# A change to a kernel

A Trainium2 kernel in raw Bass. Each change is traced through the code before it is run; then its result is given, and at the end why.

## The inputs

From the reference program:

~~~python
D_MODEL = 1024
BATCH = 1
SEQ = 256
DEPTH = 2
HEAD_DIM = 64
MEM_DIM = D_MODEL // 4
MEM_HEADS = MEM_DIM // HEAD_DIM
MEM_LEN = 256
FOX_DIM = D_MODEL - MEM_DIM
FOX_HEADS = FOX_DIM // HEAD_DIM
CONV_DIM = D_MODEL - MEM_DIM
CONV_WIDTH = 31
Q_BLOCK = 128
D_FF = ((8 * D_MODEL // 3 + 127) // 128) * 128
N_EXPERTS = 8
TOP_K = 2
EXPERT_FF = 7 * D_MODEL // 2
EXPERT_BLOCK = 128
N_FOX = (DEPTH + 1) // 2
N_CONV = DEPTH // 2
EPS = 1e-6
NEG_INF = -1e30
DEPTH_2 = 1
CHUNK = 64
N_DIFF_HEADS = 4
N_SB_HEADS = 8
DIFF_WIDTH = N_DIFF_HEADS * 2 * HEAD_DIM
SB_WIDTH = N_SB_HEADS * HEAD_DIM
MIX_WIDTH = DIFF_WIDTH + SB_WIDTH
IN_WIDTH = 3 * MIX_WIDTH
D_FF_2 = 4 * D_MODEL
ROPE_THETA = 10000.0
NORM_EPS = 1e-6
N_MOD = 6
_drawn_inputs = setup_inputs
def setup_inputs(seed=0):
    out = dict(first_inputs(seed))
    for name, value in second_inputs(seed + 1).items():
        if name != "x":
            out[name + "_2"] = value
    return out
def setup_inputs(seed=0):
    import zlib
    import numpy as np
    out = dict(_drawn_inputs(seed))
    spreads = {}
    factors = {'norm_mix': 3.631,
     'norm_mem': 8.0,
     'g_mq': 8.0,
     'g_mk': 8.0,
     'fox_g_q': 8.0,
     'fox_g_k': 7.895,
     'conv_b_in': 3.987,
     'conv_dw_b': 3.052,
     'conv_ln_g': 4.541,
     'conv_ln_b': 5.178,
     'ada_b_2': 3.416,
     'mix_norm_g_2': 8.0,
     'lambda_q1_2': 8.0,
     'lambda_k1_2': 8.0,
     'lambda_k2_2': 8.0,
     'diff_subln_g_2': 158.892,
     'ffn_norm_g_2': 18.603,
     'final_norm_g_2': 23.795}
    for name, (base, spread) in spreads.items():
        noise = np.random.default_rng([zlib.crc32(name.encode()), seed]).standard_normal(out[name].shape)
        drawn = base * np.exp(spread * noise) if base else spread * noise
        out[name] = __import__('jax').numpy.asarray(drawn.astype(out[name].dtype))
    for name, factor in factors.items():
        out[name] = (out[name] * factor).astype(out[name].dtype)
    return out
~~~

## The kernel

This version passes the check below. Parts that the changes do not touch are left out, as marked.

~~~python
from contextlib import ExitStack
import numpy as np
import concourse.bass as bass
from concourse import mybir
F32 = mybir.dt.float32
F32R = mybir.dt.float32r
I32 = mybir.dt.int32
U32 = mybir.dt.uint32
ALU = mybir.AluOpType
ACT = mybir.ActivationFunctionType
AX_X = mybir.AxisListType.X
P = 128
D = 1024
KT = D // P
T = 256
TT = T // P
HD = 64
FOX_HEADS = 12
MEM_HEADS = 4
FOX = FOX_HEADS * HD
# ... lines 21 to 23 left out
TAPS = 31
PAD = TAPS - 1
DIAG_RING = 8
SHARED = 20
PE_CONV = [(3, tap) for tap in range(SHARED)] + [(c, tap) for c in (4, 5) for tap in range(TAPS)]
# ... lines 29 to 52 left out
RAW = 6
SPL = 3
C_ID, C_HEAD, C_ONES = 0, P, 2 * P
C_EPS = 3 * P
C_ROT = C_EPS + 1
# ... lines 58 to 132 left out
UNITS_A = (["mk0", "mv0", "mq0"] + [f"{w}{j}" for w in ("fq", "fk", "fv") for j in range(3)]
# ... lines 134 to 137 left out
UNITS = UNITS_A + UNITS_B
# ... lines 139 to 143 left out
POS0 = len([name for name in UNITS_A if name in POS])
MOE_ORDER = [(name[0], int(name[1:]), half) for name in ffn_order(MOE_CH, ("g", "u"), "d") for half in range(2)]
MOE_UNITS = len(MOE_ORDER)
assert MOE_UNITS % RAW == 0 and MOE_UNITS % SPL == 0
MOE_USES = {6: ["T0", "T2", "T4", "T6", "G1"], 7: ["T1", "T3", "T5", "G0"]}
# ... lines 149 to 155 stand in the diff
        if not own_drain:
            self.drains[bank] += 1
        if not own_signal:
            self.fills[bank] += 1
def build(nc, x_dram, mem_dram, c_dram, cst_dram, cols_dram, main_dram, moe_dram, out):
    ctx = ExitStack()
    with ctx:
        def sb(name, shape, dt=F32):
            return ctx.enter_context(nc.sbuf_tensor(name, shape, dt))
        sems = {}
        def sem(name):
            if name not in sems:
                sems[name] = ctx.enter_context(nc.semaphore(name))
            return sems[name]
# ... lines 170 to 172 left out
        xh = sb("xh", [P, KT, T], F32R)
        xl = sb("xl", [P, KT, T], F32R)
# ... lines 175 to 178 left out
        sqz = sb("sqz", [P, 2048])
# ... lines 180 to 190 left out
        gq8 = sb("gq8", [P, 3])
# ... lines 192 to 199 left out
        plan_f = sb("plan_f", [P, 16, 16])
# ... lines 201 to 216 left out
        def cc(at, n=P):
            return cst[:, at:at + n]
        ident, headones, ones, rot = cc(C_ID), cc(C_HEAD), cc(C_ONES), cc(C_ROT)
# ... lines 220 to 222 left out
        def view(at, a, b, base=None):
            return (big if base is None else base)[:, at:at + a * b].rearrange("p (a b) -> p a b", a=a)
        qT = view(0, 8, T)
        kz = view(2048, 16, T)
        vv = view(6144, TT, 1024)
        mem0 = view(0, KT, T)
# ... lines 229 to 247 left out
        sel = view(5120, TT, CAP)
        scat = big[:, 5376:5376 + T]
        last_sel = view(5632, TT, CAP)
# ... lines 251 to 258 stand in the diff
        logits = rn_mem[0:E, :]
        router_w = cols[:, V_RT:V_END].rearrange("p (k n) -> p k n", k=KT)
        sb_b = view(0, 4, 3 * P, sqz)
# ... lines 262 to 269 left out
        ps = ctx.enter_context(nc.psum_tensor("ps", [P, 8, 512], F32))
# ... lines 271 to 274 left out
        S = Sessions()
        def product(name, b):
            S.add(name, b, own_signal=True)
# ... lines 278 to 281 left out
        product("mv0", 1)
        S.add("qsum0", 4)
        S.add("foxf", 2)
        product("mq0", 3)
# ... lines 286 to 305 stand in the diff
            dict(kind="mem", head=h, q=q1[:, h // 2, :], k=mkz1[:, h, :],
                 v=[mv1[:, t, HD * h:HD * h + HD] for t in range(TT)], row=HD * (h % 2), m=HD, to=CT + h // 2)
            for h in range(MEM_HEADS)])
        diff_maps = add_maps([
            dict(kind="diff", head=m, q=qT[:, m // 2, :], k=kz[:, m, :],
                 v=[vv[:, t, P * (m // 2):P * (m // 2) + P] for t in range(TT)], row=0, m=P, to=m // 2)
# ... lines 312 to 335 stand in the diff
        for j in range(4):
            product(f"down0_{j}", 4 + j)
        product("mk1", 1)
        S.add("nsum3", 4)
        product("mv1", 2)
# ... lines 341 to 362 left out
        before_moe = list(S.drains)
# ... lines 364 to 391 left out
        for j in range(4):
            product(f"wo{j}", j)
        S.add("nsum6", 4)
        for c in range(FF2_CH):
            product(f"a{c}", c % 4)
        for j in range(4):
# ... lines 398 to 404 stand in the diff
                pe.wait_ge(sem(f"drained{b}"), k)
        def wait_filled(eng, name):
            b, k, _ = S.at[name]
            eng.wait_ge(sem(f"filled{b}"), k)
        def wait_drained(eng, name):
            b, _, k = S.at[name]
            eng.wait_ge(sem(f"drained{b}"), k + 1)
# ... lines 412 to 417 left out
        def wait_done(eng, name, nb=None):
            eng.wait_ge(sem("unit_done"), past_moe(POS[name] + 1, nb))
# ... lines 420 to 424 left out
        SPLIT_STREAM = {name: s for s, name in enumerate(("mem0", "x", "ffn0", "mem1", "mix1", "mix2", "ffn2"))}
# ... lines 426 to 429 left out
        POOL_TILES = {"mem0": 0, "x": 5, "ffn0": 0, "mem1": KT, "mix1": 0, "mix2": 0, "ffn2": 0}
        def wait_lo(eng, name, k=None):
            before = list(POOL_TILES)[:SPLIT_STREAM[name]]
            by_pool, mine = sum(POOL_TILES[b] for b in before), POOL_TILES[name]
            if mine and (k is None or k < mine):
                eng.wait_ge(sem("norm_lo_pool"), by_pool + (mine if k is None else k + 1))
            if mine < KT and (k is None or k >= mine):
                eng.wait_ge(sem("norm_lo_dve"), KT * len(before) - by_pool + (KT if k is None else k + 1) - mine)
        block = ctx.enter_context(nc.Block())
        @block.sync
        def _(sp):
            def load(n, nb=None):
                if n >= RAW:
                    before = UNITS[n - RAW]
                    if before not in POS:
                        sp.wait_ge(sem("ada_done"), int(before[3:]) + 1)
                    elif n >= U0 + RAW or n < U0:
                        sp.wait_ge(sem("lo_ready"), past_moe(POS[before] + 1, nb))
# ... lines 448 to 456 left out
            sp.dma_start(flat(mem0), mem_dram).then_inc(sem("ld_mem"), 16)
# ... lines 458 to 460 left out
            for n in range(1, U0):
                load(n)
                if n == NUMBER["u2"]:
                    sp.wait_ge(sem("upad_zeroed"), 1)
                    sp.dma_start(x_rows.rearrange("a p f -> p a f"),
                                 zeros.unsqueeze(1).broadcast_to([P, MAXBLK + 1, D])).then_inc(sem("rows_zeroed"), 16)
                    sp.dma_start(y_rows[E - 1:MAXBLK + 1, :, :].rearrange("a p f -> p a f"),
                                 zeros.unsqueeze(1).broadcast_to([P, MAXBLK + 2 - E, D])).then_inc(sem("rows_zeroed"), 16)
# ... lines 469 to 495 left out
            for half in range(2):
                k = KT // 2 * half
                wait_raw(sp, "final", k + KT // 2 - 1)
                sp.dma_start(out[:, T * k:T * (k + KT // 2)],
                             sqz[:, T * k:T * (k + KT // 2)]).then_inc(sem("stored"), 16)
            sp.wait_ge(sem("stored"), 32)
        @block.gpsimd
        def _(pool):
            def zero_keys(keys, name):
                pool.memset(keys[:, :, :], 0.0).then_inc(sem(name), 1)
            def subtract_hi(name, src=normed):
                for k in range(POOL_TILES[name]):
                    wait_hi(pool, name, k)
# ... lines 509 to 518 stand in the diff
                    pool.wait_ge(sem("att_rsum"), a + 1)
                    pool.tensor_scalar(att_p[:, a % 3, 0:w0], att_p[:, a % 3, 0:w0], rsum[:, a % 3, 0:1], None,
                                       ALU.mult).then_inc(sem("att_probs"), 1)
                    pool.tensor_scalar(att_p[:, a % 3, w0:w1], att_p[:, a % 3, w0:w1], rsum[:, a % 3, 1:2], None,
                                       ALU.mult).then_inc(sem("att_probs"), 1)
            normalise(fox_maps)
            pool.wait_ge(sem("att_pv"), len(fox_maps))
            pool.dma_start(big[:, 3328:3328 + KT * T], mem_dram).then_inc(sem("ld_mem1"), 16)
            pool.dma_start(c_row, c_dram.broadcast_to([P, D])).then_inc(sem("ld_c"), 16)
# ... lines 528 to 600 left out
        def _(act):
# ... lines 602 to 612 left out
            def split_after(name, nb=None):
                p = POS[name] + SPL
                if p >= len(SPLIT):
                    return
                if nb is None and p >= POS0:
                    wait_loaded(act, U0 + p - POS0)
                    wait_done(act, name)
                    act.activation(wh[:, p % SPL, :], raw[:, (U0 + p - POS0) % RAW, :],
                                   ACT.Copy).then_inc(sem("hi_ready"), 1)
                else:
                    split_hi(p, nb)
# ... lines 624 to 634 left out
            def norm_hi(name, src=normed):
                for k in range(KT):
                    wait_raw(act, name, k)
                    act.activation(xh[:, k, :], src[:, k, :], ACT.Copy).then_inc(sem("norm_hi"), 1)
# ... lines 639 to 648 left out
            def qk_sd(k):
                wait_filled(act, f"qsum{k}")
                if k >= 2:
                    wait_drained(act, QK_UNITS[k - 2])
                act.activation(att_p[:, k % 2, :], bank(f"qsum{k}"), ACT.Sqrt, scale=1.0 / HD,
                               bias=eps).then_inc(drained(f"qsum{k}"), 1)
            def values_out(name, dst, nb=None):
                wait_done(act, name, nb)
                act.activation(dst, bank(name).rearrange("p (a b) -> p a b", a=TT), ACT.Copy).then_inc(drained(name), 1)
# ... lines 658 to 673 left out
            wait_done(act, "mv0")
# ... lines 675 to 684 left out
            qk_square(1, "mq0")
            split_after("mq0")
            for j in range(6):
                name = UNITS_A[3 + j]
                qk_square(2 + j, name)
# ... lines 690 to 703 stand in the diff
                for i in range(n + PV_LAG + 1):
                    if before:
                        before(i)
                    if i < n:
                        a = a0 + i
                        w0, w1 = (P, 3 * P) if maps[a]["kind"] != "mem" else (T, 2 * T)
                        act.wait_ge(sem("att_max"), 2 * (a + 1))
                        for t, (lo, hi) in enumerate(((0, w0), (w0, w1))):
                            act.activation(att_p[:, a % 3, lo:hi], att_p[:, a % 3, lo:hi], ACT.Exp,
                                           bias=nmx[:, a % 3, t:t + 1],
                                           accum_out=ssum[:, a % 3, t:t + 1]).then_inc(sem("att_exp"), 1)
                    if 0 <= i - T_LAG < n:
                        a = a0 + i - T_LAG
                        w = 3 * P if maps[a]["kind"] != "mem" else 4 * P
                        wait_filled(act, f"pT{a}")
                        if a >= 2:
                            act.wait_ge(sem("att_pv"), a - 1)
                        act.activation(att_pT[:, a % 2, 0:w], bank(f"pT{a}")[:, 0:w],
                                       ACT.Copy).then_inc(drained(f"pT{a}"), 1)
                    if 0 <= i - PV_LAG - 1 < n and (i - PV_LAG - 1) % 2 == 1 and maps[a0]["kind"] != "diff":
                        g = (a0 + i - PV_LAG - 1) // 2
                        act.wait_ge(sem("att_pv"), 2 * (g + 1))
                        act.activation(xh[:, maps[2 * g]["to"], :], bank(f"pv{g}")[:, 0:T],
# ... lines 727 to 739 stand in the diff
            act.wait_ge(sem("ld_c"), 16)
            act.activation(c_row, c_row, ACT.Silu).then_inc(sem("c_ready"), 1)
            def hidden_hi(c, name):
# ... lines 743 to 798 left out
            def convolved(c):
                act.wait_ge(sem("tap_used"), taps_through(PE_CONV, c))
                act.activation(cacc[:, c, :], bank(f"conv{c}")[:, 0:T], ACT.Identity,
                               bias=cols[:, V_DWB + c:V_DWB + c + 1]).then_inc(drained(f"conv{c}"), 1)
            def meanwhile(i):
# ... lines 804 to 815 left out
            for c in range(CT):
                act.wait_ge(sem("ln_centred"), c + 1)
                act.activation(sqz[:, T * c:T * c + T], cacc[:, c, :], ACT.Square).then_inc(sem("ln_sq"), 1)
# ... lines 819 to 822 left out
            def conv_hi(c):
                act.wait_ge(sem("conv_silu"), c + 1)
                act.activation(xh[:, c, :], cacc[:, c, :], ACT.Copy).then_inc(sem("conv_hi"), 1)
# ... lines 826 to 857 left out
            with act.Fori(0, nb) as i:
                def split_next(j):
                    n, p = U0 + j + SPL, POS0 + j + SPL
                    act.wait_ge(sem(f"ring_loaded{n % RAW}"), i * (16 * MOE_UNITS // RAW) + 16 * (n // RAW + 1))
                    act.wait_ge(sem("unit_done"), i * MOE_UNITS + POS0 + j + 1)
                    act.activation(wh[:, p % SPL, :], raw[:, n % RAW, :], ACT.Copy).then_inc(sem("hi_ready"), 1)
                def turned_hi(c):
                    b, per, use = MOE_BANK[f"T{c}"]
                    act.wait_ge(sem(f"moe_filled{b}"), i * per + use + 1)
                    act.activation(ah[:, c % 2, :], ps[:, b, :], ACT.Copy).then_inc(sem("moe_hid_hi"), 1)
                for j, (kind, c, half) in enumerate(MOE_ORDER):
                    if kind == "g" and half == 1:
                        act.wait_ge(sem("unit_done"), i * MOE_UNITS + POS0 + j + 1)
                        act.activation(sg[:, c % 2, :], ps[:, 2 * (c % 2), :], ACT.Silu).then_inc(sem("moe_silu"), 1)
# ... lines 872 to 876 left out
                    if (kind, c) == ("d", MOE_CH - 2):
                        b, per, use = MOE_BANK[f"G{half}"]
                        act.wait_ge(sem(f"moe_filled{b}"), i * per + use + 1)
                        act.activation(four_of(xgh, half), ps[:, b, :], ACT.Copy).then_inc(sem("gather_hi"), 1)
# ... lines 881 to 903 left out
            act.wait_ge(sem("keys_zeroed"), 2)
# ... lines 905 to 919 left out
            act.wait_ge(sem("att_pv"), len(maps))
            for j in range(2):
                for g in range(2):
                    wait_drained(act, f"pv{diff_maps[0] // 2 + 2 * j + g}")
                act.activation(att_pT[:, j, :], pair_of(qT, j), ACT.Square).then_inc(sem("sub_sq"), 1)
            for g in range(SB_PAIRS + 1):
# ... lines 926 to 941 left out
                if g >= 1:
                    act.wait_ge(sem("sub_out"), g)
                    act.activation(xh[:, g - 1, :], qT[:, g - 1, :], ACT.Copy).then_inc(sem("sub_hi"), 1)
# ... lines 945 to 967 left out
        def _(pe):
            mm = nc.tensor.matmul
            pe.wait_ge(sem("ld_cst"), 16)
            def exact(out_, left, right, start, stop, **kw):
                (lh, ll), (rh, rl) = left, right
                mm(out_, lh, rh, start=start, stop=False, **kw)
                mm(out_, lh, rl, start=False, stop=False, **kw)
                return mm(out_, ll, rh, start=False, stop=stop, **kw)
            def weights(name, k, nb=None):
                pe.wait_ge(sem("lo_ready"), past_moe(POS[name] + 1, nb))
                s = POS[name] % SPL
                return [w[:, s, :].rearrange("p (k n) -> p k n", k=k) for w in (wh, wl)]
# ... lines 980 to 995 left out
            def by_channels(name, nb=None, ready=None):
                h, l = weights(name, KT, nb)
                claim(pe, name)
                steps = [(t, k) for k in range(KT) for t in range(2)] if ready else [(t, k) for t in range(2) for k in range(KT)]
                for t, k in steps:
                    if ready and t == 0:
                        ready(k)
                    c = slice(P * t, P * t + P)
                    ins = exact(bank(name)[:, T * t:T * t + T], (h[:, k, c], l[:, k, c]), (xh[:, k, :], xl[:, k, :]),
                                k == 0 and (t == 0 or not ready), k == KT - 1, skip_group_check=bool(ready))
                ins.then_inc(sem("unit_done"), 1)
            def arriving(stream):
                return lambda k: wait_lo(pe, stream, k)
            def by_tokens(name, nb=None):
                h, l = weights(name, KT, nb)
                claim(pe, name)
                for t in range(TT):
                    for k in range(KT):
                        c = slice(P * t, P * t + P)
                        ins = exact(bank(name)[:, T * t:T * t + T], (xh[:, k, c], xl[:, k, c]), (h[:, k, :], l[:, k, :]),
                                    k == 0, k == KT - 1)
                ins.then_inc(sem("unit_done"), 1)
# ... lines 1018 to 1025 left out
            def down(name, acc, c, last, count, nb=None):
# ... lines 1027 to 1038 left out
                ins.then_inc(sem("unit_done"), 1)
# ... lines 1040 to 1050 left out
            for j in range(6):
                by_channels(UNITS_A[3 + j])
                head_sum(1 + j)
                if j == 0:
# ... lines 1055 to 1061 left out
                    mm(cum[0:FOX_HEADS, P:T], lf[:, 1, :], tri, start=False, stop=True)
                    mm(cum[:, T:T + FOX_HEADS], tri, lf[:, 0, :], start=True, stop=True)
                    mm(cum[:, T + FOX_HEADS:T + 2 * FOX_HEADS], ones, lf[:, 0, :], start=True, stop=False)
                    mm(cum[:, T + FOX_HEADS:T + 2 * FOX_HEADS], tri, lf[:, 1, :], start=False,
                       stop=True).then_inc(filled("cum"), 1)
# ... lines 1067 to 1089 stand in the diff
                        order = (0, 2, 1, 3) if maps[a]["kind"] == "mem" else (0, 1, 2)
                        turn(f"pT{a}", [(P * c, att_p[:, a % 3, P * o:P * o + P]) for c, o in enumerate(order)])
# ... lines 1092 to 1097 stand in the diff
                        wait_drained(pe, f"pT{a}")
                        pT = att_pT[:, a % 2, :]
                        second = m["kind"] == "diff" and a % 2 == 1
                        last = m["kind"] != "diff" or a % 2 == 1
                        mm(o[:, 0:T], m["v"][0], pT[:, 0:T], start=not second, stop=False, skip_group_check=True)
                        if m["kind"] == "mem":
                            ins = mm(o[:, 0:T], m["v"][1], pT[:, T:2 * T], start=False, stop=last,
                                     skip_group_check=True)
                        else:
                            ins = mm(o[:, P:T], m["v"][1], pT[:, T:T + P], start=False, stop=last,
                                     skip_group_check=True)
# ... lines 1109 to 1124 stand in the diff
                if name[0] == "d":
                    down(name, "down0_", c, FF0_CH - 1, c + 1)
                else:
                    by_channels(name, ready=arriving("ffn0") if name == "g0" else None)
            by_channels("mk1", ready=arriving("mem1"))
# ... lines 1130 to 1137 left out
            def convolve(first, last):
                for n in range(first, last):
                    c, tap = PE_CONV[n]
                    if n == 0:
                        pe.wait_ge(sem("glu"), 3)
                    if tap == 0:
                        claim(pe, f"conv{c}")
                    pe.wait_ge(sem("diag_ready"), n + 1)
                    mm(bank(f"conv{c}")[:, 0:T], diag[:, n % DIAG_RING, :], upad[:, c, tap:tap + T], start=(tap == 0),
                       stop=(n + 1 == taps_through(PE_CONV, c))).then_inc(sem("tap_used"), 1)
            for name in ("mk1", "mv1", "mq1"):
                wait_drained(pe, name)
            attention(mem_maps, lambda i: convolve(len(PE_CONV) * i // MEM_STEPS, len(PE_CONV) * (i + 1) // MEM_STEPS))
            def co_part(name, k0, outs, rows=None):
                h, l = weights(name, 2)
                first, last = name == "co0", name == "co3"
                steps = [(o, k) for o in outs for k in range(2)] if rows is None else [(o, k) for k in rows for o in outs]
                for o, k in steps:
                    n = slice(P * o, P * o + P)
                    ins = exact(bank(f"co{o // 2}")[:, T * (o % 2):T * (o % 2) + T], (h[:, k, n], l[:, k, n]),
                                (xh[:, k0 + k, :], xl[:, k0 + k, :]), first and k == 0 and o % 2 == 0,
# ... lines 1159 to 1162 left out
            def lnvar(cs):
                for c in cs:
                    pe.wait_ge(sem("ln_sq"), c + 1)
                    ins = mm(bank("lnvar")[:, 0:T], ones, sqz[:, T * c:T * c + T], start=(c == 0), stop=(c == CT - 1),
                             skip_group_check=True)
# ... lines 1168 to 1176 left out
            for g in range(mem_maps[0] // 2, mem_maps[0] // 2 + 2):
                wait_drained(pe, f"pv{g}")
# ... lines 1179 to 1184 left out
            co_part("co0", CT, range(2, KT)).then_inc(sem("unit_done"), 1)
            for j in range(1, 4):
# ... lines 1187 to 1194 left out
                ins.then_inc(sem("unit_done"), 1)
            def norm_pair(k, j, src):
# ... lines 1197 to 1199 left out
                for c in (2 * j, 2 * j + 1):
                    ins = mm(bank(f"nsum{k}")[:, 0:T], ones, src[:, T * c:T * c + T], start=(c == 0), stop=(c == KT - 1),
                             skip_group_check=True)
                if j == KT // 2 - 1:
                    ins.then_inc(filled(f"nsum{k}"), 1)
            def router_pair(j):
# ... lines 1206 to 1209 left out
                for k in (2 * j, 2 * j + 1):
                    ins = mm(bank("router")[0:E, 0:T], router_w[:, k, :], hT[:, k, :], start=(k == 0), stop=(k == KT - 1),
                             skip_group_check=True)
# ... lines 1213 to 1242 left out
            mm(b[:, 2 * E:3 * E], ones, M[:, E:2 * E], start=False, stop=True,
               skip_group_check=True).then_inc(filled("mcum"), 1)
# ... lines 1245 to 1258 left out
            def tokens_of_earlier_blocks(psum, j):
                for c in range(2):
                    o = 2 * j + c
                    for t in range(TT):
                        at = T * c + P * t
                        mm(psum[:, at:at + P], y_kept[:, t, P * o:P * o + P], ident, start=(c == 0 and t == 0), stop=False,
                           skip_group_check=True)
            def scatter(psum, j):
                for c in range(2):
                    o = 2 * j + c
                    ins = mm(psum[:, T * c:T * c + T], y_tok[:, P * o:P * o + P], scat, start=False, stop=True,
                             skip_group_check=True)
# ... lines 1271 to 1273 left out
            with pe.Fori(0, nb) as i:
# ... lines 1275 to 1278 left out
                def spare(use):
                    b, per, at = MOE_BANK[use]
                    pe.wait_ge(sem(f"moe_drained{b}"), i * per + at + 1)
                    return ps[:, b, :], sem(f"moe_filled{b}")
# ... lines 1283 to 1285 left out
                def turned(c):
                    pe.wait_ge(sem("moe_prod"), i * MOE_CH + c + 1)
                    psum, done = spare(f"T{c}")
                    for f in range(4):
                        ins = pe.transpose(psum[:, P * f:P * f + P], sg[:, c % 2, P * f:P * f + P], ident)
                    ins.then_inc(done, 1)
# ... lines 1292 to 1323 left out
                    ins.then_inc(sem("unit_done"), 1)
# ... lines 1325 to 1370 left out
            for g in range(SB_PAIRS + 1):
                for i in pair(g):
# ... lines 1373 to 1377 left out
                    mm(x[:, T:T + P], sufx, m[:, T:T + P], start=True, stop=True,
                       skip_group_check=True).then_inc(filled(f"sbx{i}"), 1)
                for i in pair(g + 2):
                    sb_scores(i)
                for i in pair(g - 1):
# ... lines 1383 to 1388 left out
                    mm(o[:, P:T], v[1], sb_a[:, i % 2, T:T + P], start=False, stop=True,
                       skip_group_check=True).then_inc(sem("sb_pv"), 1)
# ... lines 1391 to 1404 left out
        def _(dve):
# ... lines 1406 to 1421 left out
            def split_after(name, nb=None):
                p = POS[name] + SPL
                if p >= len(SPLIT):
                    return
                if nb is None and p >= POS0:
                    dve.wait_ge(sem("hi_ready"), p + 1)
                    rest(wl[:, p % SPL, :], raw[:, (U0 + p - POS0) % RAW, :],
                         wh[:, p % SPL, :]).then_inc(sem("lo_ready"), 1)
                else:
                    split_lo(p, nb)
# ... lines 1432 to 1440 left out
            def norm_lo(name, src=normed):
                for k in range(POOL_TILES[name], KT):
                    wait_hi(dve, name, k)
                    rest(xl[:, k, :], src[:, k, :], xh[:, k, :]).then_inc(sem("norm_lo_dve"), 1)
            def norm_split(name, src, gain, scale, dst=normed):
                for k in range(KT + 2):
# ... lines 1447 to 1449 left out
                    if k >= 2:
                        wait_hi(dve, name, k - 2)
                        rest(xl[:, k - 2, :], dst[:, k - 2, :], xh[:, k - 2, :]).then_inc(sem("norm_lo_dve"), 1)
# ... lines 1453 to 1462 left out
            def qk_scale(name, outs):
                k = QK_UNITS.index(name)
                r = att_p[:, k % 2, :]
                wait_drained(dve, f"qsum{k}")
                link(V.reciprocal(r, r))
                heads = bank(name).rearrange("p (a b) -> p a b", a=2)
                r2 = r.rearrange("p (a b) -> p a b", a=2)
                for dst, lo, hi, gain in outs:
                    ins = stt(dst, heads[lo:hi, :, :], gain[lo:hi, :], r2[lo:hi, :, :], ALU.mult, ALU.mult)
                ins.then_inc(drained(name), 1)
# ... lines 1473 to 1482 left out
            V.tensor_tensor(lam[:, 1:2], lam[:, 4:5], headones[:, HD:HD + 1], ALU.mult).then_inc(sem("lam_prod"), 1)
# ... lines 1484 to 1492 left out
            dve.wait_ge(sem("keys_zeroed"), 1)
# ... lines 1494 to 1504 left out
            split_after("mq0")
            for j in range(6):
                split_after(UNITS_A[3 + j])
# ... lines 1508 to 1521 stand in the diff
            def attention(rng, meanwhile=None):
                n, a0 = len(rng), rng[0]
                for i in range(n + PV_LAG + 1):
                    if i < n:
                        a = a0 + i
                        m, s, p = maps[a], bank(f"sc{a}"), att_p[:, a % 3, :]
                        wait_filled(dve, f"sc{a}")
                        if a >= 3:
                            wait_filled(dve, f"pT{a - 3}")
# ... lines 1531 to 1551 left out
                    if 0 <= i - 1 < n:
                        a = a0 + i - 1
                        dve.wait_ge(sem("att_exp"), 2 * (a + 1))
                        ins = V.reciprocal(rsum[:, a % 3, :], ssum[:, a % 3, :])
                        if maps[a]["kind"] == "diff" and a % 2 == 1:
                            link(ins)
                            ins = V.tensor_scalar(rsum[:, a % 3, :], rsum[:, a % 3, :], lam[:, 6:7], None, ALU.mult)
                        ins.then_inc(sem("att_rsum"), 1)
                    if 0 <= i - PV_LAG - 1 < n and (i - PV_LAG - 1) % 2 == 1:
                        g = (a0 + i - PV_LAG - 1) // 2
                        o, to = bank(f"pv{g}")[:, 0:T], maps[2 * g]["to"]
                        if maps[a0]["kind"] == "diff":
                            dve.wait_ge(sem("att_pv"), 2 * (g + 1))
                            V.tensor_copy(qT[:, to, :], o).then_inc(drained(f"pv{g}"), 1)
                        else:
                            dve.wait_ge(sem("mix_hi"), g + 1)
                            rest(xl[:, to, :], o, xh[:, to, :]).then_inc(drained(f"pv{g}"), 1)
                    if meanwhile:
                        meanwhile(i)
            dve.wait_ge(sem("ld_cst_rest"), 16)
            attention(fox_maps, lambda i: [split_after(name) for name in FOX_SPLITS.get(i, ())])
            def residual(name, j):
# ... lines 1574 to 1584 stand in the diff
            def modulation(j):
                n = NUMBER[f"ada{j}"]
                wait_loaded(dve, n)
# ... lines 1588 to 1634 left out
            def convolve(first, last):
                for n in range(first, last):
                    c, tap = DVE_CONV[n]
                    w = col(V_TAP + CT * tap + c)
                    u = upad[:, c, tap:tap + T]
                    if tap == 0:
                        ins = V.tensor_scalar(cacc[:, c, :], u, w, col(V_DWB + c), ALU.mult, ALU.add)
                    else:
                        if c == 3 and tap == SHARED:
                            wait_drained(dve, "conv3")
                        else:
                            dve.wait_ge(sem("conv_tap"), tap_in_chunk_behind(DVE_CONV, n) + 1)
                        ins = stt(cacc[:, c, :], u, w, cacc[:, c, :], ALU.mult, ALU.add)
                    ins.then_inc(sem("conv_tap"), 1)
# ... lines 1649 to 1664 left out
            def meanwhile(i):
# ... lines 1666 to 1681 left out
            for c in range(CT):
                dve.wait_ge(sem("conv_hi"), c + 1)
                rest(xl[:, c, :], cacc[:, c, :], xh[:, c, :]).then_inc(sem("conv_lo"), 1)
# ... lines 1685 to 1719 left out
            V.tensor_scalar(plan_f[:, 4, 0:E], cnt, float(CAP), None, ALU.is_gt).then_inc(drained("mcum"), 1)
# ... lines 1721 to 1772 left out
            with dve.Fori(0, nb) as i:
# ... lines 1774 to 1781 left out
                for j, (kind, c, half) in enumerate(MOE_ORDER):
                    if (kind, half) == ("u", 1):
                        dve.wait_ge(sem("unit_done"), i * MOE_UNITS + POS0 + j + 1)
# ... lines 1785 to 1792 left out
                    if (kind, c) == ("d", MOE_CH - 2):
                        b = MOE_BANK[f"G{half}"][0]
                        dve.wait_ge(sem("gather_hi"), i * 2 + 2 + half + 1)
                        rest(four_of(xgl, half), ps[:, b, :], four_of(xgh, half)).then_inc(sem(f"moe_drained{b}"), 1)
# ... lines 1797 to 1808 left out
            dve.wait_ge(sem("keys_zeroed"), 2)
            def rope(j):
# ... lines 1811 to 1820 left out
                if j < 2:
                    V.tensor_tensor(qT[:, 2 * j:2 * j + 2, :], t1, t2, ALU.add).then_inc(sem("rope_done"), 1)
# ... lines 1823 to 1834 left out
            wait_filled(dve, f"pT{len(maps) - 1}")
# ... lines 1836 to 1842 left out
            def sub_rest(q):
                dve.wait_ge(sem("sub_hi"), q + 1)
                rest(xl[:, q, :], qT[:, q, :], xh[:, q, :]).then_inc(sem("sub_lo"), 1)
            def sb_rest(g):
                dve.wait_ge(sem("sb_hi"), g + 1)
                rest(xl[:, 4 + g, :], bank(f"sbo{g}")[:, 0:T], xh[:, 4 + g, :]).then_inc(drained(f"sbo{g}"), 1)
            for i in (*pair(0), *pair(1)):
                distance(i)
            for g in range(SB_PAIRS):
# ... lines 1852 to 1865 left out
                stt(qT[:, g, :], qT[:, g, :], lam[:, 7:8], r, ALU.mult, ALU.mult).then_inc(sem("sub_out"), 1)
# ... lines 1867 to 1913 left out
def units_by_columns(w):
    return w.reshape(KT, P, -1, T).transpose(2, 1, 0, 3).reshape(-1, P, UW)
def units_by_rows(w):
    return w.reshape(-1, 2, P, D).transpose(0, 2, 1, 3).reshape(-1, P, UW)
def main_units(A):
    fox, kv, win = A["fox_w_in"][0], A["w_mem_kv"], A["w_in_2"][0]
    by_name = {}
    def put(prefixes, units):
        per = len(units) // len(prefixes)
        for p, prefix in enumerate(prefixes):
            for j in range(per):
                by_name[f"{prefix}{j}"] = units[p * per + j]
    for layer in range(2):
# ... lines 1927 to 1933 stand in the diff
    put(("ci",), units_by_columns(A["conv_w_in"][0][:, :2 * CONV]))
    by_name["mq1"], = units_by_columns(A["conv_w_in"][0][:, 2 * CONV:])
    put(("ada",), units_by_rows(A["ada_w_2"][0].T))
    co = A["conv_w_out"][0]
# ... lines 1938 to 1946 left out
    for j, (kind, c, half) in enumerate(MOE_ORDER):
# ... lines 1948 to 1953 left out
def vector_columns(A):
    c = np.empty((P, V_END), np.float32)
    def put(at, v):
        v = v.reshape(-1, P).T
        c[:, at:at + v.shape[1]] = v
    def twin(at, first, second):
        put(at, np.concatenate([first.reshape(-1, HD), second.reshape(-1, HD)], 1))
    for at, name in ((V_MIX, "norm_mix"), (V_MEM, "norm_mem"), (V_FFN, "norm_ffn"), (V_CB, "conv_b_in"),
                     (V_DWB, "conv_dw_b"), (V_LNG, "conv_ln_g"), (V_LNB, "conv_ln_b"), (V_MIX2, "mix_norm_g_2"),
                     (V_FFN2, "ffn_norm_g_2"), (V_FIN2, "final_norm_g_2"), (V_SUB, "diff_subln_g_2"),
                     (V_ADA, "ada_b_2"), (V_TAP, "conv_dw")):
        put(at, A[name])
    for at, name in ((V_FGQ, "fox_g_q"), (V_FGK, "fox_g_k"), (V_GMQ, "g_mq"), (V_GMK, "g_mk")):
# ... lines 1967 to 1975 left out
def kernel(**inputs):
    import concourse.bacc as bacc
    from concourse.bass_utils import run_bass_kernel_spmd
    A = {name: np.asarray(a) for name, a in inputs.items()}
# ... lines 1980 to 1986 left out
        drams.append(nc.dram_tensor(name, a.shape, F32, kind="ExternalInput").ap())
# ... lines 1988 to 1992 left out
~~~

## The check

Each version is built for the chip and then run in the instruction-level simulator with its race detector on. The run must end, and the outputs must be finite and agree with the reference within bounds. A version can fail by a data race, a semaphore race, a deadlock, NaN or inf, wrong values, a read of memory that it has not written, or a refusal by the build. The simulator fills memory that was never written with NaN and refuses most reads of bytes that still belong to an earlier tile.

## Change 1, to the kernel above

~~~diff
--- before.py
+++ after.py
@@ -149,7 +149,7 @@
 MOE_BANK = {use: (b, len(uses), j) for b, uses in MOE_USES.items() for j, use in enumerate(uses)}
 class Sessions:
     def __init__(self):
-        self.fills, self.drains, self.at = [0] * 8, [0] * 8, {}
+        self.fills, self.drains, self.at = [0] * 10, [0] * 10, {}
     def add(self, name, bank, own_signal=False, own_drain=False):
         assert name not in self.at, name
         self.at[name] = (bank, self.fills[bank] + 1, self.drains[bank])
@@ -251,8 +251,8 @@
         last_sel_b = view(4096, TT, CAP)
         sb_l = view(2048, 4, 3 * P)
         normed = view(0, KT, T, sqz)
-        selh = sqz[:, 0:FOX_HEADS * P].rearrange("p (h m) -> p h m", h=FOX_HEADS)
-        negc = sqz[:, FOX_HEADS * P:FOX_HEADS * P + T]
+        q_odd = view(0, FOX // P, T, sqz)
+        negc = plan_f[:, :, :].rearrange("p a b -> p (a b)")
         xgh = flat(xh)[:, 0:KT * CAP].rearrange("p (a b) -> p a b", a=KT)
         xgl = flat(xl)[:, 0:KT * CAP].rearrange("p (a b) -> p a b", a=KT)
         sg = att_p
@@ -286,20 +286,21 @@
         product("fq0", 7)
         S.add("qsum1", 5)
         S.add("cum", 6)
-        for j in range(1, 6):
-            product(f"{'fq' if j < 3 else 'fk'}{j % 3}", j % 4)
+        for j, b in zip(range(1, 6), (0, 1, 2, 3, 6)):
+            product(f"{'fq' if j < 3 else 'fk'}{j % 3}", b)
             S.add(f"qsum{1 + j}", 4 + (1 + j) % 2)
         product("fv0", 7)
         S.add("qsum7", 5)
-        product("fv1", 6)
-        product("fv2", 2)
+        product("fv1", 4)
+        product("fv2", 7)
         maps = []
         def add_maps(kinds):
             first = len(maps)
             maps.extend(kinds)
             return range(first, len(maps))
         fox_maps = add_maps([
-            dict(kind="fox" if h < FOX_HEADS else "mem", head=h, q=qT[:, h // 2, :], k=kz[:, h, :],
+            dict(kind="fox" if h < FOX_HEADS else "mem", head=h,
+                 q=(q_odd if h % 2 and h < FOX_HEADS else qT)[:, h // 2, :], k=kz[:, h, :],
                  v=[vv[:, t, HD * h:HD * h + HD] for t in range(TT)], row=HD * (h % 2), m=HD, to=h // 2)
             for h in range(FOX_HEADS + MEM_HEADS)])
         mem_maps = add_maps([
@@ -312,24 +313,24 @@
             for m in range(8)])
         T_LAG, PV_LAG = 3, 4
         MEM_STEPS = MEM_HEADS + PV_LAG
-        FOX_SPLITS = {16: ("fv0",), 20: ("fv1", "fv2")}
+        FOX_SPLITS = {2: ("fv0",), 5: ("fv1",), 7: ("fv2",), 11: ("fo0",), 15: ("fo1",), 19: ("fo2",)}
         MEM_SPLITS = {4: "ci4", 5: "ci2", 6: "ci5"}
         DVE_MEM_SPLITS = {5: "ci4", 7: "ci2"}
         DIFF_SPLITS = {9: "sv0", 10: "sv1"}
-        def add_attention(rng):
+        def add_attention(rng, turned=(2, 3), out=(4, 5)):
             n, a0 = len(rng), rng[0]
             for i in range(n + PV_LAG):
                 if i < n:
                     S.add(f"sc{a0 + i}", (a0 + i) % 2)
                 if 0 <= i - T_LAG < n:
-                    S.add(f"pT{a0 + i - T_LAG}", 2 + (a0 + i) % 2)
+                    S.add(f"pT{a0 + i - T_LAG}", turned[(a0 + i) % len(turned)])
                 if 0 <= i - PV_LAG < n and (i - PV_LAG) % 2 == 0:
                     g = (a0 + i - PV_LAG) // 2
-                    S.add(f"pv{g}", 4 + g % 2, own_signal=True)
-        add_attention(fox_maps)
+                    S.add(f"pv{g}", out[g % 2], own_signal=True)
+        add_attention(fox_maps, (2,), (8, 9))
         for j in range(4):
-            product(f"fo{j}", j)
-        S.add("nsum2", 6)
+            product(f"fo{j}", 4 + j)
+        S.add("nsum2", 3)
         for c in range(FF0_CH):
             product(f"g{c}", 2 * c % 3)
             product(f"u{c}", (2 * c + 1) % 3)
@@ -398,7 +399,8 @@
             product(f"down2_{j}", 4 + j)
         S.add("nsum7", 0)
         def bank(name):
-            return ps[:, S.at[name][0], :]
+            b = S.at[name][0]
+            return ps[:, b, :] if b < 8 else ps[:, 3, T * (b - 8):T * (b - 8) + T]
         def claim(pe, name):
             b, _, k = S.at[name]
             if k:
@@ -509,10 +511,23 @@
                     pool.tensor_tensor(xl[:, k, :], src[:, k, :], xh[:, k, :].bitcast(F32),
                                        ALU.subtract).then_inc(sem("norm_lo_pool"), 1)
             zero_keys(kz, "keys_zeroed")
+            wait_lo(pool, "mem0")
+            pool.wait_ge(sem("keys_zeroed"), 1)
+            pool.memset(qT[HD:P, 0:FOX // P, :], 0.0).then_inc(sem("queries_zeroed"), 1)
+            pool.wait_ge(sem("queries_zeroed"), 1)
+            pool.memset(qT[HD:HD + 1, 0:FOX // P, :], 1.0).then_inc(sem("queries_one"), 1)
+            pool.wait_ge(sem("queries_one"), 1)
             subtract_hi("x")
             wait_filled(pool, "foxf")
             wait_lo(pool, "x")
-            pool.memset(negc, 0.0).then_inc(sem("negc_zeroed"), 1)
+            pool.memset(q_odd[0:HD, :, :], 0.0).then_inc(sem("queries_zeroed"), 1)
+            pool.wait_ge(sem("queries_zeroed"), 2)
+            pool.memset(q_odd[0:1, :, :], 1.0).then_inc(sem("queries_one"), 1)
+            pool.wait_ge(sem("queries_one"), 2)
+            pool.wait_ge(sem("negc_ready"), 1)
+            for odd in range(2):
+                pool.dma_start(kz[HD * (1 - odd):HD * (1 - odd) + 1, odd:FOX_HEADS:2, :],
+                               negc[odd:FOX_HEADS:2, :]).then_inc(sem("bias_rows"), 16)
             def normalise(rng):
                 for a in rng:
                     w0, w1 = (P, 3 * P) if maps[a]["kind"] != "mem" else (T, 2 * T)
@@ -690,14 +705,12 @@
                 split_after(name)
                 qk_sd(1 + j)
                 if j == 0:
-                    act.wait_ge(sem("negc_zeroed"), 1)
                     wait_filled(act, "cum")
                     act.activation(negc[0:FOX_HEADS, :], bank("cum")[0:FOX_HEADS, 0:T], ACT.Copy,
                                    scale=-1.0).then_inc(sem("negc_ready"), 1)
-            for j in range(3):
-                values_out(f"fv{j}", vv[:, :, T * j:T * j + T])
-                if j == 0:
-                    qk_sd(7)
+            values_out("fv0", vv[:, :, 0:T])
+            qk_sd(7)
+            values_out("fv1", vv[:, :, T:2 * T])
             warm(ACT.Exp)
             def attention(rng, meanwhile=None, before=None):
                 n, a0 = len(rng), rng[0]
@@ -727,13 +740,16 @@
                                        ACT.Copy).then_inc(sem("mix_hi"), 1)
                     if meanwhile:
                         meanwhile(i)
-            attention(fox_maps, lambda i: [split_after(name) for name in FOX_SPLITS.get(i, ())])
+            def beside_fox(i):
+                if i == 3:
+                    values_out("fv2", vv[:, :, 2 * T:3 * T])
+                for name in FOX_SPLITS.get(i, ()):
+                    split_after(name)
+            attention(fox_maps, beside_fox)
             warm(ACT.Sqrt)
             for j in range(4):
                 wait_drained(act, f"fo{j}")
                 square(hT, sqz, j)
-                if j < 3:
-                    split_after(f"fo{j}")
             norm_sd(2, rn)
             split_after("fo3")
             norm_hi("ffn0")
@@ -1067,23 +1083,36 @@
             by_tokens("fv0")
             head_sum(7)
             by_tokens("fv1")
-            by_tokens("fv2")
-            def attention(rng, meanwhile=None):
+            def fox_ready(h):
+                if h == FOX_HEADS:
+                    wait_drained(pe, "mk0")
+                    wait_drained(pe, "mq0")
+                elif h < FOX_HEADS and h % 4 == 0:
+                    wait_drained(pe, f"fq{h // 4}")
+                    wait_drained(pe, f"fk{h // 4}")
+            def values_ready(h):
+                if h == FOX_HEADS:
+                    wait_drained(pe, "mv0")
+                elif h < FOX_HEADS and h % 4 == 0:
+                    wait_drained(pe, f"fv{h // 4}")
+                if h == 0:
+                    wait_drained(pe, "fk1")
+            def attention(rng, meanwhile=None, scored=None, ready=None, values=None):
                 n, a0 = len(rng), rng[0]
                 for i in range(n + PV_LAG):
                     if i < n:
                         a = a0 + i
                         m, s = maps[a], bank(f"sc{a}")
                         full = m["kind"] == "mem"
+                        if ready:
+                            ready(i)
                         claim(pe, f"sc{a}")
                         for t, (at, nk) in enumerate(((0, T), (T, T)) if full else ((0, P), (P, T))):
-                            fox = m["kind"] == "fox"
                             ins = mm(s[:, at:at + nk], m["q"][:, P * t:P * t + P], m["k"][:, 0:nk],
-                                     start=True, stop=not fox)
-                            if fox:
-                                ins = mm(s[:, at:at + nk], selh[:, m["head"], :], negc[:, 0:nk],
-                                         start=False, stop=True)
+                                     start=True, stop=True)
                         ins.then_inc(filled(f"sc{a}"), 1)
+                    if scored:
+                        scored(i)
                     if 0 <= i - T_LAG < n:
                         a = a0 + i - T_LAG
                         pe.wait_ge(sem("att_probs"), 2 * (a + 1))
@@ -1092,6 +1121,8 @@
                     if 0 <= i - PV_LAG < n:
                         a = a0 + i - PV_LAG
                         m, g = maps[a], a // 2
+                        if values:
+                            values(i - PV_LAG)
                         if a % 2 == 0:
                             claim(pe, f"pv{g}")
                         o = bank(f"pv{g}")[m["row"]:m["row"] + m["m"], :]
@@ -1109,16 +1140,40 @@
                         ins.then_inc(sem("att_pv"), 1)
                     if meanwhile:
                         meanwhile(i)
-            pe.wait_ge(sem("keys_zeroed"), 1)
-            for name in ["mk0", "mv0", "mq0"] + UNITS_A[3:12]:
-                wait_drained(pe, name)
-            pe.wait_ge(sem("negc_ready"), 1)
-            pe.wait_ge(sem("selh_ready"), 1)
-            attention(fox_maps)
-            for g in range(8):
+            def fo_rows(g):
+                name, k = f"fo{g // 2}", g % 2
+                if g == 0:
+                    for j in range(4):
+                        claim(pe, f"fo{j}")
+                h, l = weights(name, 2)
                 wait_drained(pe, f"pv{g}")
-            for j in range(4):
-                by_channels(f"fo{j}")
+                for o in range(KT):
+                    n = slice(P * o, P * o + P)
+                    ins = exact(bank(f"fo{o // 2}")[:, T * (o % 2):T * (o % 2) + T], (h[:, k, n], l[:, k, n]),
+                                (xh[:, g, :], xl[:, g, :]), g == 0 and o % 2 == 0, g == KT - 1, skip_group_check=True)
+                    if g == KT - 1 and o in (1, 3, 5):
+                        ins.then_inc(sem("fo_out"), 1)
+                if k:
+                    ins.then_inc(sem("unit_done"), 1)
+            def last_values(t):
+                h, l = weights("fv2", KT)
+                if t == 0:
+                    claim(pe, "fv2")
+                for k in range(KT):
+                    c = slice(P * t, P * t + P)
+                    ins = exact(bank("fv2")[:, T * t:T * t + T], (xh[:, k, c], xl[:, k, c]), (h[:, k, :], l[:, k, :]),
+                                k == 0, k == KT - 1)
+                if t:
+                    ins.then_inc(sem("unit_done"), 1)
+            def beside_fox(i):
+                if i in (0, 2):
+                    last_values(i // 2)
+                if i % 2 and i >= 7:
+                    fo_rows((i - 7) // 2)
+            pe.wait_ge(sem("queries_one"), 2)
+            pe.wait_ge(sem("bias_rows"), 32)
+            attention(fox_maps, scored=beside_fox, ready=fox_ready, values=values_ready)
+            fo_rows(KT - 1)
             norm_sum(2)
             for name in ffn_order(FF0_CH, ("g", "u"), "d"):
                 c = int(name[1:])
@@ -1508,14 +1563,13 @@
                 if j == 0:
                     qk_scale("mq0", [(qT[:, 6:8, :], 0, P, gq8[:, 1:2])])
                     wait_lo(dve, "x")
-                    V.tensor_copy(selh, ident[:, 0:FOX_HEADS].unsqueeze(2).broadcast_to([P, FOX_HEADS, P])).then_inc(
-                        sem("selh_ready"), 1)
                     wait_filled(dve, "cum")
                     dve.wait_ge(sem("negc_ready"), 1)
                     V.tensor_copy(flat(ctok), bank("cum")[:, T:T + 2 * FOX_HEADS]).then_inc(drained("cum"), 1)
                     wait_drained(dve, "cum")
                 elif j < 4:
-                    qk_scale(f"fq{j - 1}", [(qT[:, 2 * j - 2:2 * j, :], 0, P, gq8[:, 0:1])])
+                    qk_scale(f"fq{j - 1}", [(qT[0:HD, 2 * j - 2:2 * j, :], 0, HD, gq8[:, 0:1]),
+                                            (q_odd[HD:P, 2 * j - 2:2 * j, :], HD, P, gq8[:, 0:1])])
                 else:
                     keys(f"fk{j - 4}", kz, 4 * (j - 4), col(V_FGK))
             keys("fk2", kz, 8, col(V_FGK))
@@ -1574,11 +1628,11 @@
                 h2 = pair_of(hT, j)
                 V.tensor_tensor(h2, h2, bank(name), ALU.add).then_inc(drained(name), 1)
             for j in range(4):
-                wait_done(dve, f"fo{j}")
+                if j < 3:
+                    dve.wait_ge(sem("fo_out"), j + 1)
+                else:
+                    wait_done(dve, "fo3")
                 residual(f"fo{j}", j)
-                if j < 2:
-                    split_after(f"fo{j}")
-            split_after("fo2")
             norm_rms(2, rn)
             norm_split("ffn0", hT, gains(V_FFN), rn)
             split_after("fo3")
@@ -1927,7 +1981,7 @@
         by_name[f"mk{layer}"], by_name[f"mv{layer}"] = units_by_columns(kv[layer])
     by_name["mq0"], = units_by_columns(fox[:, 3 * FOX + FOX_HEADS:])
     put(("fq", "fk", "fv"), units_by_columns(fox[:, :3 * FOX]))
-    put(("fo",), units_by_columns(A["fox_w_out"][0]))
+    put(("fo",), units_by_rows(A["fox_w_out"][0]))
     put(("g",), units_by_columns(A["ffn_w_gate"][0]))
     put(("u",), units_by_columns(A["ffn_w_up"][0]))
     put(("d",), units_by_rows(A["ffn_w_down"][0]))
~~~

### Trace

1. Hunks in order.
 - `Sessions` counters grow from 8 to 10.
 - `selh` goes; `q_odd` is `sqz[:, 0:1536]` as [P,6,256], `negc` is `plan_f` flattened to [P,256].
 - Banks: fq1, fq2, fk0, fk1, fk2 in 0, 1, 2, 3, 6; fv1 in 4, fv2 in 7.
 - Odd fox heads take `q_odd`. `FOX_SPLITS` moves. Fox pT uses bank 2 only, pv uses "banks" 8 and 9, fo uses 4 to 7, nsum2 uses 3.
 - `bank()` maps 8 and 9 to the two 256-column halves of `ps[:, 3, :]`.
 - Pool: memsets of unused query halves and ones rows; two DMAs of `negc` into `kz`; semaphores `queries_zeroed`, `queries_one`, `bias_rows`.
 - ACT: fv2 evacuation moves to attention step 3, and splits move.
 - PE: partial waits, last fv2 product inside attention, `fo_rows` inside attention, `fo_out`.
 - DVE: fq split into two halves, residual waits on `fo_out`. Host: fo weights by rows.

2. Is the score still the same number? Head 0: query rows 0–63 in `qT`, row 64 is 1, rows 65–127 are 0; `kz` row 64 receives `negc[0]`. Head 1: rows 64–127 in `q_odd`, row 0 is 1, rows 1–63 are 0; `kz` row 0 receives `negc[1]`. `HD * (1 - odd)` gives 64 and 0, and `odd:FOX_HEADS:2` selects matching heads on both sides. The old one-hot product added the same key row. The values agree.

3. Are the reused bytes free? `qT` overlays `mem0` (both at 0). `wait_lo(pool, "mem0")`: POOL_TILES is 0, so it waits `norm_lo_dve >= 8`, after every normalised tile. `q_odd` overlays `normed`. `wait_lo(pool, "x")` waits 5 on the Pool count and 8 - 0 + 8 - 5 = 11 on the DVE count, and `wait_filled(pool, "foxf")` precedes it. DVE writes `q_odd[HD:P, ...]` for fq0 at j = 1, after `wait_lo(dve, "x")` at j = 0. The Pool and DVE halves are disjoint. The zero-then-one memsets have a wait between them, as does the key zeroing before the DMA. The 12 `negc` rows read are exactly the 12 that ACT writes. Earlier use of `plan_f` would lie in omitted lines; no printed line has any.

4. Does PE wait for the bias? Two DMAs add 16 each, `bias_rows >= 32` is the full count of both, and `queries_one >= 2` covers both ones rows. DMA shapes are [1,6,256] and [6,256], 1536 elements each; no printed line shows a rule against it, and the Trainium skill does not say.

5. Weights and slots. `split_after(name)` splits three units further: fv0 prepares fo0 at step 2, fv1 prepares fo1 at 5, fv2 prepares fo2 at 7, fo0 prepares fo3 at 11. PE finishes fv2 at i = 2, and `fo_rows(1)`, ending fo0, runs at i = 9. ACT at 11 waits on PE at 9, which needs pv1 drained at ACT and DVE step 8. There is no cycle. fo1 ends at PE i = 13 (`fo_rows(3)`) for split step 15, fo2 at 17 for 19. `fo_rows(6)` is at 19 and `fo_rows(7)` follows. unit_done order remains fv0, fv1, fv2, fo0 to fo3.

6. fv2 reads `xh` as the x stream at PE i = 0 and 2, while attention overwrites `xh[:, 0, :]`. ACT waits `att_pv >= 2` for that, and the second PV product is at PE i = 5. Closed by PE order. Its bank 7 claim waits fv0 drained by ACT before attention; `values_out("fv2")` at ACT step 3 precedes value use at PE i = 12.

7. fo accumulation: banks 4 to 7, `start` only for g = 0 and even o. The odd o finds cleared bits and overwrites, so the two column groups coexist. `claim` for the four banks waits on fv1, qsum7, fk2, fv2. `fo_out` after o = 1, 3, 5 at g = 7 is after the last write of banks 4, 5, 6, and fo3 waits unit_done. The row layout `units_by_rows` matches `weights(name, 2)`. This also holds.

8. Virtual banks 8 and 9. `S.add(f"pv{g}", out[g % 2], ...)` gives pv0 "8", pv1 "9", pv2 "8". Their claims use `drained8` and `drained9` separately, so pv1 claims nothing from pv0, yet both lie in physical bank 3, on partitions 0–127. Formerly they were banks 4 and 5. Entry is safe: `values_ready(0)` waits fk1, the earlier tenant of bank 3. Is a write of one half ordered against reads of the other half?

9. First trip, g = 0. PE completes pv0 with a = 1 at i = 5. ACT reads pv0 at its step 6, after `act.wait_ge(sem("att_pv"), 2 * (g + 1))` = 2; DVE reads it after `mix_hi >= 1` and then increments `drained8`. PE at i = 6 starts a = 2 into pv1. Its waits there are: claim of sc6 (DVE's handling of sc4), `att_probs >= 8` for map 3, the claim of pT3 (bank 2, pT2 copied), `claim(pe, "pv1")` with k = 0, and `wait_drained(pe, "pT2")`. ACT copies pT2 at its step 5, before the step 6 read of pv0. None follows the pv0 reads. The first PE wait on pv0 drained is in `fo_rows(0)` at i = 7, one step later than the write.

10. Could timing still keep them apart? At i = 6 PE issues the pT3 transposes, then the a = 2 products. ACT at step 6 must copy pT3, which needs those transposes, then read pv0. So a = 2's two fp32 products run beside ACT's pT3 copy and its pv0 read, with DVE's pv0 read after that; no wait separates them.

11. Middle and last trips. At g = 3, ACT and DVE read pv3 at step 12 while PE at i = 12 writes pv4 for a = 8; `fo_rows(3)` waits only at i = 13. At g = 6, PE at i = 18 writes pv7 for a = 14, and `fo_rows(6)` waits at i = 19. Only pv7 has no successor; nsum2 in bank 3 comes after `fo_rows(7)`, which waits pv7. So the overlap recurs seven times.

12. Is disjoint columns enough? The Trainium skill's PSUM page says two engines touching one bank and 32-partition quadrant at once collide, disjoint columns included, and that the hardware does not arbitrate. PE's a = 2 output covers partitions 0–63 and the ACT and DVE reads cover 0–127, so quadrants 0 and 1 are shared. This is a bank conflict that nothing orders. The a = 2 `start` also clears bits of bank 3 there, but pv0 is already complete, so no sum is lost.

13. Weighing: data flow, splits and counts hold, and no deadlock shows. The one fault is in bank 3: PE writes pv{g+1} while ACT and DVE may read pv{g}. It is first met at g = 0, before any output. Bytes are disjoint, so a detector working by bytes alone would let it through, which leaves some chance of a pass. The forecast is a race by PSUM bank conflict.

Verdict before the run: it fails with a data race (chance of passing: 27 in 100).

### Result

The version failed with a data race.

~~~text
PsumBankConflict: PSUM bank conflict (core 0): Activation READ(ps) and the earlier PE WRITE(ps) both use PSUM bank 3, partitions 0-31, and nothing orders them: the earlier instruction is PE instruction #655 and engine Activation is only synchronized with PE instructions through #653.
Prior Instruction I-3634 :  PE Matmult out=[dt.float32@ps_set+1920:[[4096, 64], [1, 128]]] in=[dt.float32@att_pT_set+256:[[1024, 128], [1, 128]], dt.float32@big_set+7296:[[8192, 128], [1, 64]]] start_tensor_calc=False stop_tensor_calc=True tile_size=(128, 64) tile_position=(0, 0)  update:S[att_pv]++1
Current Instruction I-1406 : ACT Activation wait:S[att_pv]>=2 out=[dt.float32r@xh_set:[[2048, 128], [1, 256]]] in=[dt.float32@ps_set+1536:[[4096, 128], [1, 256]], 0, 1, 0] func=ActivationFunctionType.Copy  update:S[mix_hi]++1
~~~

## Trying a fix

Trace steps 8 to 11 found this fault. PE instruction #655, writing `ps_set+1920` for map 2, is pv1 in the upper half of bank 3; the Activation reads pv0 from +1536 behind `att_pv` >= 2, which covers PE only through #653. PE must wait for the preceding `pv` drain.

~~~diff
--- before.py
+++ after.py
@@ -1125,4 +1125,6 @@
                             values(i - PV_LAG)
                         if a % 2 == 0:
+                            if g and S.at[f"pv{g}"][0] >= 8:
+                                wait_drained(pe, f"pv{g - 1}")
                             claim(pe, f"pv{g}")
                         o = bank(f"pv{g}")[m["row"]:m["row"] + m["m"], :]
~~~

DVE raises the drain after its own read, which follows ACT's through `mix_hi`, so the wait covers both readers for all seven successors. The new risk is a cycle: at PE i = 6 the sc6 and pT3 work is issued before the wait, and the pv0 readers at their step 6 need nothing later; the other even steps follow the same pattern. A later fault in the moved banks or splits could still show, but the printed claims and counts hold. Chance of passing: 84 in 100.

The patched version passed the check.

The check found nothing unordered in the patched version, though that version was not run on a chip. The wait cures the fault at all seven successors and keeps the packed halves; it gives up PE's next value products beside the reads of the other half. One correction to "which covers PE only through #653": `att_pv` >= 2 alone covers PE through map 1's second product; #653 fits the last pT3 transpose, awaited earlier in ACT's step.

## Why change 1 failed

The deciding rule, in both the message and the Trainium skill's PSUM page, is bank and 32-partition quadrant: disjoint columns do not help. Before the change, consecutive `pv` outputs lay in banks 4 and 5, and the next tenant of each bank claimed it only after the drain. A chip would be harmed if the accesses overlap in time: the page reports collision errors and wrong read data.

The trace in hindsight. The forecast was right, with the same cause and the same pair. Steps 8, 9 and 12 decided it, and they hold. The result settles the doubt in step 13: the checker works by bank, not by bytes alone. Step 5 rests on left-out lines for the order of units. The patched version keeps the one-row biases, the moved splits and `fo_rows` inside attention, and the check raised nothing against them. The trace named no second fault, and the run of the patched version showed none.

To carry over. When a change packs two double-buffered PSUM outputs into halves of one bank, check that every write of one half is ordered against the accesses that other engines make to the other half, wherever both use the same 32-partition quadrant. A wait for the other half's drain before the claim, as here, is one way. On trn2, ordering between engines goes by bank and 32-partition quadrant, so separate counters per half are not enough by themselves.
